# A change to a kernel

A Trainium2 kernel in Tile. Each change is traced through the code before it is run; then its result is given, and at the end why.

## The inputs

From the reference program:

~~~python
D_MODEL = 1024
BATCH = 1
SEQ = 2048
DEPTH = 1
MIX_W = D_MODEL
POOL_W = MIX_W // 2
POOL_GROUPS = 4
POOL_GC = POOL_W // POOL_GROUPS
POOL_WINDOWS = (2, 4, 8, 16)
RWKV_C = MIX_W - POOL_W
HEAD_N = 64
N_HEAD = RWKV_C // HEAD_N
DECAY_LORA = 64
ICLR_LORA = 64
GATE_LORA = 128
SHIFT_COLS = 3 * RWKV_C + DECAY_LORA + ICLR_LORA + GATE_LORA
IN_COLS = POOL_W + SHIFT_COLS
D_FF = ((8 * D_MODEL // 3 + 255) // 256) * 256
RMS_EPS = 1e-6
GN_EPS = 64e-5
kernel_name = "hybrid_pool_rwkv7_adaln_block"
_drawn_inputs = setup_inputs
def setup_inputs(seed: int = 0) -> dict:
    key = jax.random.key(seed)
    ks = iter(jax.random.split(key, 32))
    f32 = jnp.float32
    nrm = lambda shape, s: jax.random.normal(next(ks), shape, f32) * s
    uni = lambda shape, lo, hi: jax.random.uniform(next(ks), shape, f32, lo, hi)
    L, D, C = DEPTH, D_MODEL, RWKV_C
    return {
        "x": nrm((BATCH, SEQ, D), 1.0),
        "c": nrm((BATCH, D), 1.0),
        "ada_w": nrm((L, D, 6 * D), D ** -0.5),
        "ada_b": nrm((L, 6 * D), 0.02),
        "norm1_g": 1.0 + nrm((L, D), 0.02),
        "w_in": nrm((L, D, IN_COLS), D ** -0.5),
        "mu_shift": uni((L, SHIFT_COLS), 0.05, 0.95),
        "pool_w": nrm((L, POOL_GROUPS, POOL_GC, POOL_GC), POOL_GC ** -0.5),
        "pool_scale": 1.0 + nrm((L, POOL_W), 0.1),
        "w0": uni((L, C), -6.0, -1.0),
        "w_decay_up": nrm((L, DECAY_LORA, C), 0.5 * DECAY_LORA ** -0.5),
        "a0": nrm((L, C), 0.1),
        "w_iclr_up": nrm((L, ICLR_LORA, C), 0.5 * ICLR_LORA ** -0.5),
        "w_gate_up": nrm((L, GATE_LORA, C), GATE_LORA ** -0.5),
        "k_k": 0.85 + nrm((L, C), 0.02),
        "k_a": 1.0 + nrm((L, C), 0.02),
        "r_k": nrm((L, C), 0.1),
        "lnx_w": 1.0 + nrm((L, C), 0.02),
        "lnx_b": nrm((L, C), 0.02),
        "w_out": nrm((L, MIX_W, D), MIX_W ** -0.5),
        "norm2_g": 1.0 + nrm((L, D), 0.02),
        "w_ffn_gu": nrm((L, D, 2 * D_FF), D ** -0.5),
        "w_ffn_down": nrm((L, D_FF, D), D_FF ** -0.5),
        "final_g": 1.0 + nrm((D,), 0.02),
    }
def setup_inputs(seed=0):
    import zlib
    import numpy as np
    out = dict(_drawn_inputs(seed))
    spreads = {}
    factors = {'norm1_g': 4.846,
     'w_decay_up': 10.176,
     'a0': 5.698,
     'k_a': 3.525,
     'lnx_w': 200.0,
     'lnx_b': 200.0,
     'norm2_g': 20.513,
     'final_g': 24.374,
     'pool_scale': 6.029,
     'k_k': 64.0}
    for name, (base, spread) in spreads.items():
        noise = np.random.default_rng([zlib.crc32(name.encode()), seed]).standard_normal(out[name].shape)
        drawn = base * np.exp(spread * noise) if base else spread * noise
        out[name] = __import__('jax').numpy.asarray(drawn.astype(out[name].dtype))
    for name, factor in factors.items():
        out[name] = (out[name] * factor).astype(out[name].dtype)
    return out
~~~

## The kernel

This version passes the check below. Parts that the changes do not touch are left out, as marked.

~~~python
import math
import concourse.bass as bass
import concourse.tile as tile
from concourse import mybir
F32 = mybir.dt.float32
F32R = mybir.dt.float32r
AF = mybir.ActivationFunctionType
ALU = mybir.AluOpType
PSUM = bass.MemoryType.PSUM
DRAM = bass.MemoryType.DRAM
D = 1024
T = 2048
KT = D // 128
TB = 512
NB = T // TB
CH = 64
NC = TB // CH
FT = 22
NZ = 18
WINS = (2, 4, 8, 16)
DEC = -0.5 * math.exp(-0.5)
COLS = {}
_o = 0
for _n, _w in (
    ("c", 8), ("n1", 8), ("n2", 8), ("fg", 8), ("ab", 48), ("mu", 14), ("ps", 4), ("w0", 4), ("a0", 4),
    ("kk", 4), ("ka", 4), ("rk", 4), ("lw", 4), ("lb", 4),
):
    COLS[_n] = (_o, _w)
    _o += _w
NCOLS = _o
CONSTS = {}
_o = 0
for _n, _w in (("id", 128), ("gm", 128), ("sm", 512), ("ic", 64)):
    CONSTS[_n] = (_o, _w)
    _o += _w
NCONST = _o
# ... lines 37 to 49 stand in the diff
    nc = tc.nc
    V, S, G, P, Q = nc.vector, nc.scalar, nc.gpsimd, nc.tensor, nc.sync
    dram = tc.alloc_tile_pool(name="dram", bufs=1, space=DRAM)
    keep = tc.alloc_tile_pool(name="keep", bufs=1)
    wp = tc.alloc_tile_pool(name="wp", bufs=1)
    col = keep.tile([128, NCOLS], F32, name="col")
    Q.dma_start(col, io["cols"])
    cst = keep.tile([128, NCONST], F32, name="cst")
    Q.dma_start(cst, io["consts"])
    def C(n):
        o, w = CONSTS[n]
        return cst[:, o : o + w]
    def K(n, i=None):
        o, w = COLS[n]
        return col[:, o : o + w] if i is None else col[:, o + i : o + i + 1]
    ident = C("id")
    one1 = keep.tile([128, 1], F32, name="one1")
    G.memset(one1, 1.0)
    sums = keep.tile([128, 3, 128], F32R, name="sums")
    raw = wp.tile([128, 8, 128], F32, tag="w", bufs=6, name="sums0")
    Q.dma_start(raw[:, 0:2, :], io["sums"])
    S.copy(sums[:, 0:2, :], raw[:, 0:2, :])
    S.activation(sums[:, 2, :], ident, AF.Identity, bias=1.0, scale=0.0)
    bd, cmat = sums[:, 0, :], sums[:, 1, :]
    ones = sums[:, 2, :].bitcast(F32)
    sel = keep.tile([128, 4, 40], F32R, name="sel")
    Q.dma_start(raw[:, 6:8, :], io["sel"])
    S.copy(sel.rearrange("p a h -> p (a h)"), raw[:, 6:8, :].rearrange("p a b -> p (a b)")[:, 0:160])
    selT = keep.tile([128, 4, 128], F32R, name="selT")
    Q.dma_start(raw[:, 2:6, :], io["selT"])
    S.copy(selT, raw[:, 2:6, :])
# ... lines 81 to 87 left out
    dPM = [dram.tile([128, 4, TB], F32, name=f"dPM{b}") for b in range(NB)]
    dX2 = [dram.tile([128, KT, TB], F32, name=f"dX2{b}") for b in range(NB)]
    pcs = keep.tile([128, NB * NC, 4], F32, name="pcs")
    dWI = [dram.tile([2, 128, 8, 128], F32, name=f"dWI{ct}") for ct in range(NZ)]
    def wload(src, n=8):
        raw = wp.tile([128, 8, 128], F32, tag="w", bufs=6, name="wraw")
        Q.dma_start(raw[:, :n, :], src)
        return raw
    def wpair():
        return (wp.tile([128, 8, 128], F32R, tag="w", bufs=6, name=name) for name in ("whi", "wlo"))
    def wsplit(raw, n=8, keep_in=None):
        hi, lo = wpair()
        S.copy(hi[:, :n, :], raw[:, :n, :])
        V.tensor_tensor(lo[:, :n, :], raw[:, :n, :], hi[:, :n, :].bitcast(F32), op=ALU.subtract)
        if keep_in is not None:
            for i, t in enumerate((hi, lo)):
                Q.dma_start(keep_in[i], t.bitcast(F32))
        return hi, lo
    def wsplit_kept(kept):
        hi, lo = wpair()
        for i, t in enumerate((hi, lo)):
            Q.dma_start(t.bitcast(F32), kept[i])
        return hi, lo
    def weights():
        srcs = []
        for b in range(NB):
            pool, first, then = [0, 1, 2, 3], [16, 17, 8, 9, 10, 11], [q + ct for ct in range(4) for q in (4, 12)]
# ... lines 115 to 129 stand in the diff
            with tc.high_priority(offset=100 if n_done > 1 else 2):
                ahead = make()
            if cur:
                yield cur
        yield ahead
    def split_one(src, n, of):
        if of and of[1]:
            return wsplit_kept(dWI[of[0]])
        return wsplit(wload(src, n), n, dWI[of[0]] if of else None)
    def strassen_parts(f):
        own = {}
        def split_pair(src, n):
            hi, lo = (four(F32R, "gw") if n == 2 else two(F32R, [128, 1, 4, 128], "gw") for _ in range(2))
            S.copy(hi, src)
            V.tensor_tensor(lo, src, hi.bitcast(F32), op=ALU.subtract)
            return hi, lo
        def halves(raw):
            return raw.rearrange("p (h k) m -> p h k m", h=2)
        def gate():
            own["g"], own["u"] = halves(wload(io["w_gu"][f])), halves(wload(io["w_gu"][FT + f]))
            return split_pair(own["g"], 2)
        def pair():
            return halves(wp.tile([128, 8, 128], F32, tag="w", bufs=6, name="ws"))
# ... lines 153 to 178 stand in the diff
    def parts(pool, tag, src, bufs, n=TB, eng=None):
        hi = pool.tile([128, n], F32R, tag=tag, name="hi", bufs=bufs)
        lo = pool.tile([128, n], F32R, tag=tag, name="lo", bufs=bufs)
        S.copy(hi, src)
        (eng or V).tensor_tensor(lo, src, hi.bitcast(F32), op=ALU.subtract)
        return hi, lo
    def zero_rows(hl):
        S.activation(hl, C("sm")[:, 0 : hl.shape[1]], AF.Copy, scale=0.0)
    def stack(hl, src):
        S.copy(hl, src)
        V.tensor_tensor(hl[0:8], src[0:8], hl[0:8].bitcast(F32), op=ALU.subtract)
    eps = keep.tile([128, 2], F32, name="eps")
    G.memset(eps[:, 0:1], 1e-6)
    G.memset(eps[:, 1:2], 64e-5)
    cact = keep.tile([128, 8], F32, name="cact")
    th8 = keep.tile([128, 8], F32, name="th8")
    S.activation(th8, K("c"), AF.Tanh, scale=0.5)
    V.scalar_tensor_tensor(th8, th8, 1.0, K("c"), op0=ALU.add, op1=ALU.mult)
    V.tensor_scalar(cact, th8, 0.5, None, op0=ALU.mult)
    omm = keep.tile([128, 14], F32, name="omm")
    V.tensor_scalar(omm, K("mu"), -1.0, 1.0, op0=ALU.mult, op1=ALU.add)
    halves = keep.tile([128, 16], F32, name="halves")
    w0h, a0h, kah, kao = (halves[:, 4 * i : 4 * i + 4] for i in range(4))
    V.tensor_scalar(w0h, K("w0"), 0.5, None, op0=ALU.mult)
    V.tensor_scalar(a0h, K("a0"), 0.5, None, op0=ALU.mult)
    V.tensor_scalar(kah, K("ka"), 0.5, None, op0=ALU.mult)
    V.tensor_scalar(kao, K("ka"), -0.5, 1.0, op0=ALU.mult, op1=ALU.add)
    mod = keep.tile([128, 48], F32, name="mod")
    gs = keep.tile([128, 16], F32, name="gs")
    G1, G2 = gs[:, 0:8], gs[:, 8:16]
    def ada_steps(acc, psum, ptag, pbufs, j, tile_of):
        for k in range(KT):
            w = tile_of(k)
            if k == 0:
                V.tensor_scalar(acc, w, cact[:, k : k + 1], None, op0=ALU.mult)
            else:
                V.scalar_tensor_tensor(acc, w, cact[:, k : k + 1], acc, op0=ALU.mult, op1=ALU.add)
            yield
        ps = psum.tile([128, TB], F32, tag=ptag, name="ada", bufs=pbufs)
        for m in range(8):
            P.matmul(ps[:, m : m + 1], acc[:, m * 128 : m * 128 + 128], one1, start=True, stop=True)
        V.tensor_tensor(mod[:, 8 * j : 8 * j + 8], ps[:, 0:8], K("ab")[:, 8 * j : 8 * j + 8], op=ALU.add)
    def rms_scale(pool, psum, ptag, pbufs, xs, last=False):
        acc = pool.tile([128, TB], F32, tag="rs", name="acc", bufs=1)
        sums = [acc]
        for k in range(KT):
            if k == 0:
                S.square(acc, xs[k])
            else:
                sq = pool.tile([128, TB], F32, tag="nt", name="sq", bufs=2)
                S.square(sq, xs[k])
                if last and k == KT - 1:
                    sums.append(sq)
                else:
                    G.tensor_tensor(acc, acc, sq, op=ALU.add)
        ps = lambda: psum.tile([128, TB], F32, tag=ptag, name="ms", bufs=pbufs)
        r4, ps = rms_column(sums, ps()), ps()
        rms_spread(r4, ps, None if last else acc)
        return ps if last else acc
    def rms_column(sums, ps):
        for j in range(4):
            for i, s in enumerate(sums):
                P.matmul(ps[:, j : j + 1], s[:, 128 * j : 128 * j + 128], one1, start=i == 0, stop=i + 1 == len(sums))
        r4 = keep.tile([128, 4], F32, tag="r4", name="r4", bufs=7)
        S.activation(r4, ps[:, 0:4], AF.Sqrt, bias=eps[:, 0:1], scale=1.0 / D)
        V.reciprocal(r4, r4)
        return r4
    def rms_spread(r4, ps, rs):
        for j in range(4):
            P.matmul(ps[:, 128 * j : 128 * j + 128], r4[:, j : j + 1].to_broadcast([128, 128]), ident, start=True, stop=True)
        if rs is not None:
            S.copy(rs, ps)
    def norm(xs, rs, gain):
        for k in range(KT):
            V.scalar_tensor_tensor(xs[k], xs[k], gain[:, k : k + 1], rs, op0=ALU.mult, op1=ALU.mult)
    def split(xs, shift, hh, hl):
        with tc.high_priority(offset=400):
            for k in range(KT):
                sh = shift[:, k : k + 1]
                S.activation(hh[k], xs[k], AF.Identity, bias=sh)
                V.scalar_tensor_tensor(hl[k], xs[k], sh, hh[k].bitcast(F32), op0=ALU.add, op1=ALU.subtract)
    def invert(pool, N, e):
        W = pool.tile([128, 32, 32], F32, tag="W", name="W", bufs=1)
        G.memset(W, 0.0)
        G.memset(W.rearrange("p a b -> p (a b)")[:, 0:1024:33], 1.0)
        for t in range(31, 0, -1):
# ... lines 265 to 273 left out
            e.tensor_tensor(W[:, 0:t, t:32], W[:, 0:t, t:32], tv, op=ALU.add)
        return W
    pe0 = tc.alloc_tile_pool(name="pe0", bufs=1, reuse_waits="tile")
    p0 = tc.alloc_tile_pool(name="p0", bufs=1, reuse_waits="tile")
    r0 = tc.alloc_tile_pool(name="r0", bufs=1, side="right", reuse_waits="tile")
    ps0 = tc.alloc_tile_pool(name="ps0", bufs=1, space=PSUM)
    psr = tc.alloc_tile_pool(name="psr", bufs=1, side="right", space=PSUM)
    turn = [0]
    def load_x(b):
        xs = []
        for k in range(KT):
            xt = pe0.tile([128, TB], F32, tag="xt", name="xt", bufs=8)
            Q.dma_start(xt, io["xT"][k, :, b * TB : (b + 1) * TB])
            xs.append(xt)
        return xs
    def ada_load(j, tags):
        get = []
        for tag in tags:
            bufs = {"zk": 4, "tmp": 4, "hh": KT, "hl": KT}.get(tag)
            if bufs:
                pool = p0 if bufs == 4 else r0
                get += [[pool.tile([128, 512], F32, tag=tag, name="adaw", bufs=bufs) for _ in range(4)] for _ in range(bufs // 4)]
# ... lines 296 to 299 left out
        for h in range(2):
            for k in range(KT):
                Q.dma_start(get[h][k], io["ada"][j, k][:, 4 * h : 4 * h + 4, :].rearrange("p a b -> p (a b)"))
        return get
    def ada_first(j, get):
        acc = pe0.tile([128, 1024], F32, tag="W", name="aacc", bufs=1)
        for h in range(2):
            a = acc[:, 512 * h : 512 * h + 512]
            ps = ps0.tile([128, TB], F32, tag="lo", name="ada", bufs=2)
            for m in range(4):
                P.matmul(ps[:, m : m + 1], get[h][0][:, m * 128 : m * 128 + 128], cact[:, 0:1], start=True, stop=True)
            for k in range(1, KT):
# ... lines 312 to 314 left out
                else:
                    V.scalar_tensor_tensor(a, t, cact[:, k : k + 1], a, op0=ALU.mult, op1=ALU.add)
            for m in range(4, 8):
                P.matmul(ps[:, m : m + 1], a[:, m * 128 - 512 : m * 128 - 384], one1, start=True, stop=True)
            c = slice(8 * j + 4 * h, 8 * j + 4 * h + 4)
            V.tensor_tensor(mod[:, c], ps[:, 0:4], K("ab")[:, c], op=ALU.add)
            V.tensor_tensor(mod[:, c], ps[:, 4:8], mod[:, c], op=ALU.add)
            if j == 1:
                g = slice(4 * h, 4 * h + 4)
                V.scalar_tensor_tensor(G1[:, g], mod[:, c], 1.0, K("n1")[:, g], op0=ALU.add, op1=ALU.mult)
# ... lines 325 to 327 left out
    rs = rms_scale(pe0, ps0, "lo", 2, xs)
    norm(xs, rs, G1)
    with tc.high_priority(offset=30):
        ada_first(0, shift1)
    def ada_rest():
        acc = pe0.tile([128, 1024], F32, tag="W", name="aacc", bufs=1)
        yield from ada_steps(acc, ps0, "lo", 2, 2, lambda k: wload(io["ada"][2, k]).rearrange("p a b -> p (a b)"))
    def ada_parts(j, acc_tile, w_tile, psum, n):
        for h in range(8 // n):
            acc = acc_tile()
            for k in range(KT):
                w = w_tile()
                Q.dma_start(w, io["ada"][j, k][:, n * h : n * h + n, :].rearrange("p a b -> p (a b)"))
                if k == 0:
                    V.tensor_scalar(acc, w, cact[:, k : k + 1], None, op0=ALU.mult)
                else:
                    V.scalar_tensor_tensor(acc, w, cact[:, k : k + 1], acc, op0=ALU.mult, op1=ALU.add)
                yield
            ps = psum()
            for m in range(n):
                P.matmul(ps[:, m : m + 1], acc[:, m * 128 : m * 128 + 128], one1, start=True, stop=True)
            c = slice(8 * j + n * h, 8 * j + n * h + n)
            V.tensor_tensor(mod[:, c], ps[:, 0:n], K("ab")[:, c], op=ALU.add)
    def ada_second():
        for j in (4, 3):
            yield from ada_parts(
                j,
                lambda: box["qn"].tile([128, 256], F32, tag="aacc", name="aacc", bufs=1),
                lambda: box["qn"].tile([128, 256], F32, tag="adaw", name="adaw", bufs=2),
                lambda: psr.tile([128, TB], F32, tag="mm", name="ada", bufs=2),
                2,
            )
        V.scalar_tensor_tensor(G2, mod[:, 32:40], 1.0, K("n2"), op0=ALU.add, op1=ALU.mult)
    rest = ada_rest()
    zv = p0.tile([128, 4, 64], F32, tag="tmp", name="zv", bufs=4)
    G.memset(zv, 0.0)
    Q.dma_start(dV[:, :, 0:64], zv)
    carry = [p0.tile([128, 16], F32, name=f"carry{i}") for i in range(2)]
    halo = [r0.tile([128, 4, 16], F32, name=f"halo{i}") for i in range(2)]
    G.memset(carry[0], 0.0)
    G.memset(halo[0], 0.0)
# ... lines 369 to 371 left out
    for b in range(NB):
        hh, hl = ([r0.tile([128, TB], F32R, tag=tag, name=tag, bufs=KT) for _ in range(KT)] for tag in ("hh", "hl"))
        split(xs, mod[:, 0:8], hh, hl)
        def project(ct, b=b):
            w = next(stream)
# ... lines 377 to 388 left out
        def shifted(ct, tag, bufs=1):
            j = ct - 4
            ps = project(ct)
            t1 = tmp_tile("t1")
# ... lines 393 to 400 left out
        def pool_out(g, b=b):
            pm = psr.tile([128, TB], F32, tag="mm", name="pm", bufs=2)
# ... lines 403 to 437 left out
        S.activation(xg, xg, AF.Tanh, scale=0.5)
        V.tensor_scalar(xg, xg, 0.5, 0.5, op0=ALU.mult, op1=ALU.add)
# ... lines 440 to 452 left out
        for ct in range(4):
            zk = shifted(8 + ct, "zk", 4)
            sq = tmp_tile("sqk")
# ... lines 456 to 465 left out
        if b + 1 < NB:
            xs = load_x(b + 1)
            rs = rms_scale(pe0, ps0, "lo", 2, xs)
# ... lines 469 to 473 left out
        N = p0.tile([128, 32, 32], F32, name="N")
        for ct in range(4):
# ... lines 476 to 507 left out
            P.matmul(pn, selT[:, ct, :], nkp, start=True, stop=True)
            V.scalar_tensor_tensor(kn, zk, K("kk", ct), pn, op0=ALU.mult, op1=ALU.mult)
# ... lines 510 to 515 left out
            Q.dma_start(dAR[b][:, :, ct, :].rearrange("c p t -> p c t"), ar2)
            q = p0.tile([128, TB], F32, name="q")
            S.activation(q, tha, AF.Identity, bias=kao[:, ct : ct + 1], scale=kah[:, ct : ct + 1])
            V.tensor_tensor(q, q, zk, op=ALU.mult)
            V.scalar_tensor_tensor(kn, tha, 1.0, kn, op0=ALU.add, op1=ALU.mult)
# ... lines 521 to 524 left out
            G.tensor_tensor(bh, bk2, pp[:, :, CH : CH + 1].to_broadcast([128, NC, 128]), op=ALU.mult)
            Q.dma_start(dBH[b][:, :, ct, :].rearrange("c p t -> p c t"), bh)
            V.scalar_tensor_tensor(q, zr, K("rk", ct), q, op0=ALU.mult, op1=ALU.mult)
            bonus = parts(p0, "hl2", q, 2, eng=G)
            if ct % 2 == 0:
                gm = p0.tile([128, 2, NC, 2, 128], F32, name="gm")
            for hf in range(2):
                ps = [ps0.tile([128, 4, 128], F32, tag="gr", name="gr", bufs=2) for _ in range(2)]
                with tc.high_priority(offset=100):
                    for c in range(4):
                        for par in range(2):
                            r = slice(64 * par, 64 * par + 64)
                            turned = P.matmul(
                                ps[par][:, c, :], bk2[r, 4 * hf + c, :], ar2[r, 4 * hf + c, :], start=True, stop=True
                            )
                if hf == 0:
                    pb = small_psum("pb")
                    with tc.issue_after(turned.ins):
# ... lines 543 to 545 left out
                    Q.dma_start(dBV[b][:, ct, :], bv)
                for par in range(2):
                    V.tensor_tensor(gm[:, ct % 2, 4 * hf : 4 * hf + 4, par, :], ps[par], gmask, op=ALU.mult)
            Q.dma_start(
                dGM[b][:, :, ct].rearrange("c p a t -> p c (a t)"), gm[:, ct % 2].rearrange("p c a t -> p c (a t)")
            )
            if ct % 2 == 1:
                g5 = gm.rearrange("p x c a t -> p (x c a) t")
                for bi in range(2):
                    q0 = 64 * bi + 32 * (ct // 2)
                    r = slice(32 * bi, 32 * bi + 32)
                    last = V.transpose(N[q0 : q0 + 32, :, :], g5[r, :, r].rearrange("p u t -> p t u"))
        if b == 0:
            Q.dma_start(dN[0], invert(pe0, N, V))
        else:
            Q.dma_start(dN[b], N)
    for _ in rest:
        pass
# ... lines 564 to 573 left out
    G.memset(Sb[0], 0.0)
    G.memset(Sb[1], 0.0)
    for tag, shape, bufs in (("N1", [128, 32, 32], 1), ("W", [128, 32, 32], 1), ("itmp", [128, 256], 1), ("m11", [32, 4, NC, 2, 32], 2)):
        for _ in range(bufs):
            pe1.tile(shape, F32, tag=tag, name=tag, bufs=bufs)
    MT = pe1.tile([128, 4, NC, 2, 64], F32, name="MT", bufs=1)
    for i in range(2):
        G.memset(MT[64 * i + 32 : 64 * i + 64].rearrange("p a c h t -> p (a c h) t")[:, :, 0:32], 0.0)
    def diagonals(b):
        N = pe1.tile([128, 32, 32], F32, tag="N1", name="N1", bufs=1)
        Q.dma_start(N, dN[b])
        W = invert(pe1, N, G) if b else N
        yield
# ... lines 587 to 589 left out
        mm = m11.rearrange("p a c h t -> p (a c h) t")
        for g in range(2):
            us = slice(32 * g, 32 * g + 32)
            for bi in range(2):
# ... lines 594 to 599 left out
                yield
            V.transpose(mm[:, us, :].rearrange("p u j -> p j u"), W[32 * g : 32 * g + 32])
            yield
    def chunk(b, c, m11, yh, yl):
# ... lines 604 to 608 left out
        Q.dma_start(g, dGM[b][c].rearrange("p x a t -> p (x a) t"))
        a = p1.tile([128, 4, 128], F32, tag="car", name="car")
        Q.dma_start(a, dAR[b][c])
        bh = p1.tile([128, 4, 128], F32, tag="cbh", name="cbh")
        Q.dma_start(bh, dBH[b][c])
        v = p1.tile([128, 4, 128], F32, tag="cv", name="cv")
        Q.dma_start(v, dV[:, :, cc * CH : cc * CH + 128])
        qs = p1.tile([128, 8, 32], F32, tag="qs", name="qs")
        ps = ps1.tile([128, 8, 32], F32, tag="gr", name="pq", bufs=1)
        for h in range(8):
            P.matmul(ps[hi, h, :], g[0:32, h, 32:64], m11[:, h // 2, c, h % 2, :], start=True, stop=True)
        S.copy(qs[hi], ps[hi])
        ps = ps1.tile([128, 8, 32], F32, tag="gr", name="pq2", bufs=1)
        for h in range(8):
            P.matmul(ps[lo, h, :], qs[hi, h, :], MT[hi, h // 2, c, h % 2, 32:64], start=True, stop=True)
        S.copy(MT[lo, :, c, :, 32:64], ps[lo].rearrange("p (a h) t -> p a h t", h=2))
        uv = p1.tile([128, 8, 64], F32, tag="uv", name="uv")
        ps = ps1.tile([128, 4, 128], F32, tag="tr", name="trv")
        for pr in range(4):
            P.transpose(ps[:, pr, :], v[:, pr, :], ident)
        S.copy(uv[64:128].rearrange("p h i -> p (h i)"), ps[64:128].rearrange("p a b -> p (a b)"))
        bt = p1.tile([128, 8, 64], F32, tag="bt", name="bt")
        ps = ps1.tile([128, 4, 128], F32, tag="tr", name="trb")
        for pr in range(4):
            P.transpose(ps[:, pr, :], bh[:, pr, :], ident)
        S.copy(bt.rearrange("p h i -> p (h i)"), ps.rearrange("p a b -> p (a b)"))
        pss = p1.tile([128, 4, 64], F32, tag="pss", name="pss")
        for par in range(2):
            r = slice(64 * par, 64 * par + 64)
            G.tensor_tensor(pss[r], sb[r, :, r], pcs[r, cc, :].unsqueeze(2).to_broadcast([64, 4, 64]), op=ALU.mult)
        with tc.high_priority(offset=100):
            px = ps1.tile([128, 8, 64], F32, tag="px", name="px")
            for h in range(8):
                box["first"] = P.matmul(px[o : o + 64, h, :], g[64:128, h, 0:64], uv[64:128, h, :], start=h == 0, stop=False, skip_group_check=True)
            for pr in range(4):
                P.matmul(
# ... lines 645 to 650 left out
            for h in range(8):
                P.matmul(pu[0:64, h, :], mt[:, h // 2, c, h % 2, :], xx[o : o + 64, h, :], start=True, stop=True)
            S.copy(uv[0:64], pu[0:64])
            pn = ps1.tile([128, 4, 64], F32, tag="us", name="pn")
            for h in range(8):
                r = slice(64 * (h % 2), 64 * (h % 2) + 64)
                P.matmul(pn[r, h // 2, :], bt[:, h, :], uv[:, h, :], start=True, stop=True)
            for par in range(2):
                r = slice(64 * par, 64 * par + 64)
                box["add"] = V.tensor_tensor(sn[r, :, r], pn[r], pss[r], op=ALU.add)
        py = ps1.tile([128, 4, 64], F32, tag="py", name="py")
        for pr in range(4):
            P.matmul(py[:, pr, :], sb[:, pr, :], a[:, pr, 64:128], start=pr == 0, stop=False, skip_group_check=True)
        for h in range(8):
            r = slice(64 * (h % 2), 64 * (h % 2) + 64)
            P.matmul(py[r, h // 2, :], uv[:, h, :], g[:, h, 64:128], start=False, stop=h >= 6, skip_group_check=True)
        t = slice(c % 4 * CH, c % 4 * CH + CH)
        S.copy(yh[:, :, t], py)
        V.tensor_tensor(yl[:, :, t], py, yh[:, :, t].bitcast(F32), op=ALU.subtract)
    HB = TB // 2
    def into(hi, lo, t):
        S.copy(hi, t)
        V.tensor_tensor(lo, t, hi.bitcast(F32), op=ALU.subtract)
    def mixer_norm(b, hf, yh, yl, mh, ml):
        cols = slice(hf * HB, hf * HB + HB)
        def all4(name):
            return box["qn"].tile([128, 4, HB], F32, tag=name, name=name, bufs=1)
        bv, gg, ce, sq = all4("bv1"), all4("gg1"), all4("ce1"), all4("sq1")
        Q.dma_start(bv, dBV[b][:, :, cols])
        Q.dma_start(gg, dG[b][:, :, cols])
        for c2 in (slice(0, 2), slice(2, 4)):
# ... lines 682 to 684 left out
            S.square(sq[:, c2, :], pc)
        hi = box["qn"].tile([128, 4, HB], F32R, tag="sqh", name="sqh", bufs=1)
        lo = box["qn"].tile([128, 4, HB], F32R, tag="sql", name="sql", bufs=1)
        into(hi, lo, sq)
        pv = ps1.tile([40, HB], F32, tag="gn", name="pv", bufs=1)
        for ct in range(4):
            P.matmul(pv, sel[:, ct, :], hi[:, ct, :], start=ct == 0, stop=False)
            P.matmul(pv, sel[:, ct, :], lo[:, ct, :], start=False, stop=ct == 3)
        sd = box["qn"].tile([40, HB], F32, tag="sd", name="sd", bufs=1)
        S.activation(sd, pv, AF.Sqrt, bias=eps[0:40, 1:2], scale=1.0 / 64)
        for t in (slice(0, 128), slice(128, 256)):
            V.reciprocal(sd[:, t], sd[:, t])
        stack(sp[0:40], sd)
        for c2 in (0, 2):
            pb = ps1.tile([128, 2, HB], F32, tag="gn", name="pr", bufs=1)
            for ct in (c2, c2 + 1):
                P.matmul(pb[:, ct - c2, :], selT[:, ct, :], sp, start=True, stop=True)
            for ct in (c2, c2 + 1):
                x = ce[:, ct, :]
                V.scalar_tensor_tensor(x, x, K("lw", ct), pb[:, ct - c2, :], op0=ALU.mult, op1=ALU.mult)
# ... lines 705 to 742 stand in the diff
    inv = {}
    second = ada_second()
    with tc.issue_after(last.ins):
        for _ in diagonals(0):
            pass
    for b in range(NB):
        steps = diagonals(b + 1) if b + 1 < NB else iter(())
        for hf in range(2):
            yh = p1y.tile([128, 4, HB], F32R, tag="yh", name="yh")
            yl = p1y.tile([128, 4, HB], F32R, tag="yl", name="yl")
            for c in range(4 * hf, 4 * hf + 4):
                chunk(b, c, inv[b], yh, yl)
                with tc.issue_after(box["add"].ins):
                    for _ in range((1, 0, 0, 2, 2, 2, 0, 0)[c]):
                        next(steps, None)
                if b == 0 and hf == 0:
                    next(last_pool_mixer)
                elif c + 1 < 4 * hf + 4:
                    out_after(b * NC + c)
                if b * NC + c >= 6:
                    with tc.issue_after(box["add"].ins):
                        for _ in range(3):
                            next(second, None)
            if b == 0 and hf == 0:
                next(last_pool_mixer, None)
                r0.release()
                r1 = box["q"] = tc.alloc_tile_pool(name="r1", bufs=1, side="right", reuse_waits="tile")
                r1n = box["qn"] = tc.alloc_tile_pool(name="r1n", bufs=1, side="right", reuse_waits="tile")
# ... lines 771 to 777 stand in the diff
    for _ in second:
        pass
    ps1.release()
    r1n.release()
    p1y.release()
    p1.release()
    pe1.release()
    p2 = box["p2"] = tc.alloc_tile_pool(name="p2", bufs=1, reuse_waits="tile")
    ps2 = tc.alloc_tile_pool(name="ps2", bufs=1, space=PSUM, reuse_waits="tile")
    dA = [dram.tile([2, 128, TB], F32, name=f"dA{f}") for f in range(FT)]
    NAMES = ("b11", "b21", "b22", "t1", "t2", "t3", "t4")
# ... lines 789 to 795 stand in the diff
            r = p2.tile([128, TB], F32, tag="rs", name="rs", bufs=2)
# ... lines 797 to 802 stand in the diff
                x = q[i, j] = temp("x2t")
                kk = k + 4 * i
                Q.dma_start(x, dX2[2 * s + j][:, kk, :])
                V.scalar_tensor_tensor(x, x, G2[:, kk : kk + 1], rs[j], op0=ALU.mult, op1=ALU.mult)
                S.activation(x, x, AF.Identity, bias=mod[:, 24 + kk : 25 + kk])
            row = {}
            def halves_of(n, t):
# ... lines 810 to 829 stand in the diff
                P.matmul(
                    ps, w[e][:, i, k, :], ops[k][name][x], start=start and k == 0 and n == 0, stop=k == 3 and n == 2,
                    skip_group_check=True,
                )
    def gate_up(f, ops):
        a, d, b = psum("ga"), psum("gd"), psum("gb")
        w = next(stream)
        product(a, w, 0, ops, "b11", True)
# ... lines 838 to 850 stand in the diff
        product(d, w, 0, ops, "b22", False)
        V.tensor_tensor(g1, d, g1, op=ALU.add)
        product(a, w, 1, ops, "t3", False)
        V.tensor_tensor(up1, a, up1, op=ALU.add)
        w = next(stream)
        yield
        product(a, w, 0, ops, "t4", False)
        for j, (g, up) in enumerate(((g1, up1), (g0, a))):
            th = temp("th")
            S.activation(th, g, AF.Tanh, scale=0.5)
            V.scalar_tensor_tensor(th, th, 1.0, g, op0=ALU.add, op1=ALU.mult)
            V.scalar_tensor_tensor(th, th, 0.5, up, op0=ALU.mult, op1=ALU.mult)
            Q.dma_start(dA[f][1 - j], th)
    def halves_of_a(s):
        ahead = None
        for b in range(2):
            for f in range(FT):
                cur = ahead
                with tc.high_priority(offset=100):
                    t = two(F32, [128, TB], "ar")
                    Q.dma_start(t, dA[f][b])
                    a = four(F32R, "a").rearrange("p h k m -> p h (k m)")
                    ahead = a[:, 0], a[:, 1]
                    into(*ahead, t)
                if cur:
                    yield cur
# ... lines 877 to 928 stand in the diff
            unit = gate_up(f, ops)
# ... lines 930 to 937 stand in the diff
                next(gate_row, None)
# ... lines 939 to 949 stand in the diff
        5,
        lambda: p2.tile([128, TB], F32, tag="rs", name="aacc", bufs=2)[:, 0:256],
        lambda: p3.tile([128, 256], F32, tag="adaw", name="adaw", bufs=2),
        lambda: psr.tile([128, TB], F32, tag="mm", name="ada", bufs=2),
# ... lines 954 to 973 stand in the diff
    psr.release()
    wp.release()
    keep.release()
    dram.release()
def layouts(i):
    import numpy as np
    f = np.float32
    def cols(a, n):
        return np.asarray(a, f).reshape(n, 128).T
    w_in = np.asarray(i["w_in"], f)[0].reshape(KT, 128, NZ, 128).transpose(2, 1, 0, 3)
    w_gu = np.asarray(i["w_ffn_gu"], f)[0].reshape(KT, 128, 2 * FT, 128).transpose(2, 1, 0, 3)
    w_out = np.asarray(i["w_out"], f)[0].reshape(KT, 128, KT, 128).transpose(2, 1, 0, 3)
    w_dn = np.asarray(i["w_ffn_down"], f)[0].reshape(FT, 128, KT, 128)
    ada = np.asarray(i["ada_w"], f)[0].reshape(KT, 128, 6, 8, 128).transpose(2, 0, 1, 3, 4)
    lora = np.concatenate(
        [
            np.pad(np.asarray(i["w_decay_up"], f)[0], ((0, 64), (0, 0))),
            np.pad(np.asarray(i["w_iclr_up"], f)[0], ((64, 0), (0, 0))),
# ... lines 992 to 995 left out
    parts = [
        ("c", i["c"]), ("n1", i["norm1_g"]), ("n2", i["norm2_g"]), ("fg", i["final_g"]), ("ab", i["ada_b"]),
# ... lines 998 to 1003 left out
    same = (s[:, None] // 64) == (t[None, :] // 64)
# ... lines 1005 to 1016 left out
    return {
        "xT": np.asarray(i["x"], f)[0].T.reshape(KT, 128, T),
        "ada": ada, "cols": allcols, "consts": consts, "sums": np.stack([blk, eye - blk / f(64)], axis=1),
        "sel": np.pad(sel.reshape(128, 160), ((0, 0), (0, 96))).reshape(128, 2, 128),
        "selT": np.pad(sel.transpose(2, 1, 0), ((0, 88), (0, 0), (0, 0))), "w_in": w_in, "w_out": w_out, "w_gu": w_gu, "w_dn": w_dn,
        "lora": lora.reshape(128, 12, 128), "poolw": np.asarray(i["pool_w"], f)[0].transpose(1, 0, 2),
    }
def kernel(**inputs):
# ... lines 1025 to 1027 left out
    arrays = {k: np.ascontiguousarray(v, dtype=np.float32) for k, v in layouts(inputs).items()}
    nc = bacc.Bacc("TRN2", target_bir_lowering=False, num_devices=1)
    io = {k: nc.dram_tensor(k, a.shape, F32, kind="ExternalInput").ap() for k, a in arrays.items()}
    io["outT"] = nc.dram_tensor("outT", (KT, 128, T), F32, kind="ExternalOutput").ap()
    with tile.TileContext(nc, schedule_with_timeline_sim=True) as tc:
        build(tc, io)
    r = run_bass_kernel_spmd(nc, [arrays], core_ids=[0])
    return np.ascontiguousarray(np.asarray(r.results[0]["outT"]).reshape(D, T).T).reshape(1, T, D)
~~~

## The check

Each version is built for the chip and then run in the instruction-level simulator with its race detector on. The run must end, and the outputs must be finite and agree with the reference within bounds. A version can fail by a data race, a semaphore race, a deadlock, NaN or inf, wrong values, a read of memory that it has not written, or a refusal by the build. The simulator fills memory that was never written with NaN and refuses most reads of bytes that still belong to an earlier tile. Tile gives a tile its slot at its first write; tiles of one tag take their slots in the order in which the code first writes them, while other ready work may be reordered; a deadlock over slots is found when the kernel is built.

## Change 1, to the kernel above

~~~diff
--- before.py
+++ after.py
@@ -37,13 +37,13 @@
 def out_plan():
     left = [[(part, b, m) for b in range(NB) for m in range(KT)] for part in range(2)]
     plan = {c: [left[part].pop(0) for part in range(2) for _ in range(OUT_COUNTS[part].get(c, 0))] for c in range(4, 32)}
-    plan["pool"], plan["rest"] = left
+    plan["rest"] = left[0] + left[1]
     return plan
 def spread(n, lo, hi):
     return {c: (n * (c - lo + 1)) // (hi - lo) - (n * (c - lo)) // (hi - lo) for c in range(lo, hi)}
 OUT_COUNTS = (
-    {**spread(10, 4, 12), **spread(8, 12, 20), **spread(6, 20, 32)},
-    {**spread(8, 10, 17), **spread(8, 18, 25), **spread(8, 26, 32)},
+    {**spread(9, 4, 12), **spread(7, 12, 22)},
+    {**spread(8, 10, 17), **spread(8, 18, 24), **spread(8, 24, 29)},
 )
 OUT_PLAN = out_plan()
 def build(tc, io):
@@ -115,15 +115,13 @@
             srcs += [(io["w_in"][ct], 8, ct, b) for ct in (first + pool + then if b + 1 < NB else first + then + pool)]
         def out(units):
             return [(io["w_out"][m][:, 4 * part : 4 * part + 4, :], 4) for part, _, m in units]
-        for key, units in OUT_PLAN.items():
-            if key != "rest":
-                srcs += out(units)
-        srcs += out(OUT_PLAN["rest"])
+        for units in OUT_PLAN.values():
+            srcs += out(units)
         todo = [(lambda src=src, n=n, of=of: split_one(src, n, of)) for src, n, *of in srcs]
         for _ in range(NB // 2):
             for f in range(FT):
                 todo += strassen_parts(f)
-            todo += [(lambda src=io["w_dn"][f]: wsplit(wload(src))) for _ in range(2) for f in range(FT)]
+            todo += [(lambda src=io["w_dn"][f]: wsplit(wload_four(src))) for _ in range(2) for f in range(FT)]
         ahead = None
         for n_done, make in enumerate(todo):
             cur = ahead
@@ -153,26 +151,30 @@
         def s12():
             g, u = own["g"], own["u"]
             t = own["s"] = pair()
-            G.tensor_tensor(t[:, 0], u[:, 0], u[:, 1], op=ALU.add)
-            G.tensor_tensor(t[:, 1], t[:, 0], g[:, 0], op=ALU.subtract)
+            V.tensor_tensor(t[:, 0], u[:, 0], u[:, 1], op=ALU.add)
+            V.tensor_tensor(t[:, 1], t[:, 0], g[:, 0], op=ALU.subtract)
             return split_pair(t, 2)
         def s43():
             g, u = own["g"], own["u"]
             t = pair()
-            G.tensor_tensor(t[:, 0], g[:, 1], own["s"][:, 1], op=ALU.subtract)
-            G.tensor_tensor(t[:, 1], g[:, 0], u[:, 0], op=ALU.subtract)
+            V.tensor_tensor(t[:, 0], g[:, 1], own["s"][:, 1], op=ALU.subtract)
+            V.tensor_tensor(t[:, 1], g[:, 0], u[:, 0], op=ALU.subtract)
             return split_pair(t, 2)
         return [gate, s12, s43, lambda: split_pair(own["u"][:, 1:2], 1)]
     box = {}
     stream = weights()
     def four(dt, name):
         return box["p2"].tile([128, 2, 4, 128], dt, tag="four", name=name, bufs=7)
+    def wload_four(src):
+        raw = four(F32, "wraw").rearrange("p h k m -> p (h k) m")
+        Q.dma_start(raw, src)
+        return raw
     def two(dt, shape, name):
         return box["p3"].tile(shape, dt, tag="two", name=name, bufs=4)
     def mm3(ps, w, x, start, stop):
         P.matmul(ps, w[0], x[0], start=start, stop=False)
         P.matmul(ps, w[0], x[1], start=False, stop=False)
-        P.matmul(ps, w[1], x[0], start=False, stop=stop)
+        box["mm"] = P.matmul(ps, w[1], x[0], start=False, stop=stop)
     def mm2(ps, w, x):
         P.matmul(ps, w, x[0], start=True, stop=False)
         P.matmul(ps, w, x[1], start=False, stop=True)
@@ -705,38 +707,45 @@
                 V.scalar_tensor_tensor(x, x, K("lb", ct), bv[:, ct, :], op0=ALU.add, op1=ALU.add)
         V.tensor_tensor(ce, ce, gg, op=ALU.mult)
         into(mh[:, :, cols], ml[:, :, cols], ce)
-    rwkv_part, pool_part = {}, {}
+    rwkv_part, pool_part, done = {}, {}, set()
     box["r4"] = {}
+    def rms_of_done():
+        b = box.pop("squares", None)
+        if b is not None:
+            box["r4"][b] = rms_column([box["acc"]], psr.tile([128, TB], F32, tag="mm", name="ms0", bufs=2))
     def out_proj(units):
-        for part, b, m in units:
+        for i, (part, b, m) in enumerate(units):
+            if i == 1 or m == 0:
+                rms_of_done()
             if part == 0 and m == 0:
-                mh = box["q"].tile([128, 4, TB], F32R, tag="mph", name="mph", bufs=1)
-                ml = box["q"].tile([128, 4, TB], F32R, tag="mpl", name="mpl", bufs=1)
-                pool_part[b] = mh, ml
+                pool_part[b] = [[box["q"].tile([128, TB], F32R, tag="mp", name="mp", bufs=8) for _ in range(4)] for _ in range(2)]
                 for g in range(4):
-                    t = box["q"].tile([128, TB], F32, tag="xr", name="pm", bufs=4)
-                    Q.dma_start(t, dPM[b][:, g, :])
-                    into(mh[:, g, :], ml[:, g, :], t)
+                    t = box["q"].tile([128, TB], F32, tag="pm", name="pm", bufs=2)
+                    with tc.high_priority(offset=100):
+                        Q.dma_start(t, dPM[b][:, g, :])
+                        into(pool_part[b][0][g], pool_part[b][1][g], t)
             mh, ml = (rwkv_part if part else pool_part)[b]
             w = next(stream)
-            xr = box["q"].tile([128, TB], F32, tag="xr", name="xr", bufs=4)
-            Q.dma_start(xr, dX2[b][:, m, :] if part else io["xT"][m, :, b * TB : (b + 1) * TB])
+            second = (1 - part, b, m) in done
+            done.add((part, b, m))
+            xr = box["q"].tile([128, TB], F32, tag="xr", name="xr", bufs=3)
+            Q.dma_start(xr, dX2[b][:, m, :] if second else io["xT"][m, :, b * TB : (b + 1) * TB])
             ps = psr.tile([128, TB], F32, tag="mm", name="po", bufs=2)
             for k in range(4):
-                mm3(ps, (w[0][:, k, :], w[1][:, k, :]), (mh[:, k, :], ml[:, k, :]), k == 0, k == 3)
+                mm3(ps, (w[0][:, k, :], w[1][:, k, :]), (mh[k], ml[k]), k == 0, k == 3)
             V.scalar_tensor_tensor(
                 xr, ps, mod[:, 16 + m : 17 + m], xr, op0=ALU.mult, op1=ALU.add
             )
             Q.dma_start(dX2[b][:, m, :], xr)
-            if part:
+            if second:
                 if m == 0:
                     box["acc"] = box["q"].tile([128, TB], F32, tag="acc0", name="acc0", bufs=1)
-                sq = box["q"].tile([128, TB], F32, tag="sq0", name="sq0", bufs=1) if m else box["acc"]
+                sq = box["q"].tile([128, TB], F32, tag="pm", name="sq0", bufs=2) if m else box["acc"]
                 S.square(sq, xr)
                 if m:
-                    G.tensor_tensor(box["acc"], box["acc"], sq, op=ALU.add)
+                    V.tensor_tensor(box["acc"], box["acc"], sq, op=ALU.add)
                 if m == KT - 1:
-                    box["r4"][b] = rms_column([box["acc"]], psr.tile([128, TB], F32, tag="mm", name="ms0", bufs=2))
+                    box["squares"] = b
     def out_after(cc):
         with tc.issue_after(box["first"].ins):
             out_proj(OUT_PLAN[cc])
@@ -771,7 +780,7 @@
             if hf == 0:
                 mh = r1.tile([128, 4, TB], F32R, tag="mh", name="mh", bufs=1)
                 ml = r1.tile([128, 4, TB], F32R, tag="ml", name="ml", bufs=1)
-                rwkv_part[b] = mh, ml
+                rwkv_part[b] = [[t[:, k, :] for k in range(4)] for t in (mh, ml)]
             mixer_norm(b, hf, yh, yl, mh, ml)
             if (b, hf) != (0, 0):
                 out_after(b * NC + 4 * hf + 3)
@@ -789,7 +798,7 @@
     def psum(name):
         return ps2.tile([128, TB], F32, tag="gu", name=name, bufs=6)
     def temp(name):
-        return p2.tile([128, TB], F32, tag="t", name=name, bufs=7)
+        return p2.tile([128, TB], F32, tag="t", name=name, bufs=6)
     def operands(s):
         rs = []
         for b in (2 * s, 2 * s + 1):
@@ -797,6 +806,7 @@
             rms_spread(box["r4"][b], psr.tile([128, TB], F32, tag="mm", name="ms", bufs=2), r)
             rs.append(r)
         ops = []
+        yield ops
         for k in range(4):
             q = {}
             for i, j in ((0, 0), (0, 1), (1, 1), (1, 0)):
@@ -810,20 +820,20 @@
                 pool = p2 if k < 3 else box["p3"]
                 row[n] = tuple(pool.tile([128, TB], F32R, tag=f"{n}{k}{e}", name=n, bufs=1) for e in "hl")
                 into(*row[n], t)
-            def less(n, x, y, eng=V):
+            def less(n, x, y):
                 t = temp("tt")
-                eng.tensor_tensor(t, x, y, op=ALU.subtract)
+                V.tensor_tensor(t, x, y, op=ALU.subtract)
                 halves_of(n, t)
                 return t
             halves_of("b11", q[0, 0])
             t1 = less("t1", q[0, 1], q[0, 0])
-            less("t3", q[1, 1], q[0, 1], G)
+            less("t3", q[1, 1], q[0, 1])
             halves_of("b22", q[1, 1])
             t2 = less("t2", q[1, 1], t1)
             halves_of("b21", q[1, 0])
             less("t4", q[1, 0], t2)
             ops.append(row)
-            yield ops
+            yield
     def product(ps, w, i, ops, name, start):
         for k in range(4):
             for n, (e, x) in enumerate(((0, 0), (0, 1), (1, 0))):
@@ -838,13 +848,13 @@
         yield
         g0 = temp("g0")
         S.copy(g0, a)
-        w2 = next(stream)
-        product(d, w2, 0, ops, "t1", True)
+        product(b, w, 1, ops, "b21", True)
+        V.tensor_tensor(g0, b, g0, op=ALU.add)
+        w = next(stream)
+        product(d, w, 0, ops, "t1", True)
         up1 = temp("up1")
         S.copy(up1, d)
-        product(b, w, 1, ops, "b21", True)
-        V.tensor_tensor(g0, b, g0, op=ALU.add)
-        product(a, w2, 1, ops, "t2", False)
+        product(a, w, 1, ops, "t2", False)
         g1 = temp("g1")
         S.copy(g1, a)
         w = next(stream)
@@ -877,52 +887,62 @@
         yield ahead
     def mm_bank(name):
         return psr.tile([128, TB], F32, tag="mm", name=name, bufs=2)
-    def down(b, acts, before):
+    def mm_bank(name):
+        return psr.tile([128, TB], F32, tag="mm", name=name, bufs=2)
+    def down(b, acts, before, make=None):
         ps = [psum("dn") for m in range(6)] + [mm_bank("dn")]
         hl, ws, x3 = [], [], []
         last = b + 1 == NB
+        apart = FT - 2 if last else FT
         def products(m, f):
             mm3(ps[m], (ws[f][0][:, m, :], ws[f][1][:, m, :]), hl[f], f == 0, f == FT - 1)
         for f in range(FT):
             ws.append(next(stream))
             hl.append(next(acts))
-            if f < FT - 2:
-                for m in range(KT - (f < 3)):
+            if f < apart:
+                for m in range(KT - (f < 2)):
                     products(m, f)
-            if f == 2:
-                before()
+            if f == 1:
+                with tc.issue_after(box["mm"].ins):
+                    next(before, None)
                 ps.append(mm_bank("dn"))
-                for i in range(3):
+                for i in range(2):
                     products(KT - 1, i)
+            elif f > 2:
+                with tc.issue_after(box["mm"].ins):
+                    next(before, None)
+            if make and f in (4, 7, 10, 13):
+                next(make)
+            if f == 15:
+                for m in range(KT):
+                    x3.append(temp("x3") if m < 6 else p3.tile([128, TB], F32, tag="x7", name="x3", bufs=2))
+                    Q.dma_start(x3[m], dX2[b][:, m, :])
         acc = p2.tile([128, TB], F32, tag="rs", name="acc", bufs=2)
         sums = [acc]
         for m in range(KT):
-            products(m, FT - 2)
-            products(m, FT - 1)
+            for f in range(apart, FT):
+                products(m, f)
             with tc.high_priority(offset=100):
-                xr = two(F32, [128, TB], "xr2")
-                Q.dma_start(xr, dX2[b][:, m, :])
-                o = temp("x3") if m < 7 else p3.tile([128, TB], F32, tag="x7", name="x3", bufs=1)
-                V.scalar_tensor_tensor(o, ps[m], mod[:, 40 + m : 41 + m], xr, op0=ALU.mult, op1=ALU.add)
-            x3.append(o)
+                V.scalar_tensor_tensor(x3[m], ps[m], mod[:, 40 + m : 41 + m], x3[m], op0=ALU.mult, op1=ALU.add)
             sq = two(F32, [128, TB], "sq") if m else acc
-            S.square(sq, o)
+            S.square(sq, x3[m])
             if m and last and m == KT - 1:
                 sums.append(sq)
             elif m:
-                G.tensor_tensor(acc, acc, sq, op=ALU.add)
-        banks = [mm_bank("ms") for _ in range(1 + last)]
-        def last_norm():
-            rms_spread(rms_column(sums, banks[0]), banks[-1], None if last else acc)
-            rs = banks[-1] if last else acc
-            for m in range(KT):
-                if last and m == KT - 1:
-                    V.scalar_tensor_tensor(x3[m], x3[m], K("fg", m), rs, op0=ALU.mult, op1=ALU.mult)
-                else:
-                    S.activation(x3[m], x3[m], AF.Copy, scale=K("fg", m))
-                    (G if m % 3 == 2 and not last else V).tensor_tensor(x3[m], x3[m], rs, op=ALU.mult)
-                Q.dma_start(io["outT"][m, :, b * TB : (b + 1) * TB], x3[m])
-        return last_norm
+                V.tensor_tensor(acc, acc, sq, op=ALU.add)
+        return last_norm(b, x3, acc, sums, [mm_bank("ms") for _ in range(1 + last)])
+    def last_norm(b, x3, acc, sums, banks):
+        last = len(banks) > 1
+        rms_spread(rms_column(sums, banks[0]), banks[-1], None if last else acc)
+        rs = banks[-1] if last else acc
+        for m in range(KT):
+            yield
+            if last and m == KT - 1:
+                V.scalar_tensor_tensor(x3[m], x3[m], K("fg", m), rs, op0=ALU.mult, op1=ALU.mult)
+            else:
+                S.activation(x3[m], x3[m], AF.Copy, scale=K("fg", m))
+                V.tensor_tensor(x3[m], x3[m], rs, op=ALU.mult)
+            Q.dma_start(io["outT"][m, :, b * TB : (b + 1) * TB], x3[m])
     def units(s, ops, earlier):
         before = None
         for f in range(FT):
@@ -930,8 +950,8 @@
             next(unit)
             if before:
                 next(before, None)
-            else:
-                earlier()
+            for _ in range(1 if f == 0 else 2):
+                next(earlier, None)
             next(unit)
             before = unit
             if s == 0 and f >= 2:
@@ -939,11 +959,18 @@
                 next(gate_row, None)
         next(before, None)
     make = operands(0)
-    out_proj(OUT_PLAN["pool"])
-    rows, n = OUT_PLAN["rest"], len(OUT_PLAN["rest"])
-    for i in range(3):
+    rows = OUT_PLAN["rest"]
+    with tc.issue_after(box["first"].ins):
+        out_proj(rows[:8])
+    with tc.issue_after(box["add"].ins):
+        ops = next(make)
         next(make)
-        out_proj(rows[n * i // 3 : n * (i + 1) // 3])
+        out_proj(rows[8:16])
+    next(make)
+    out_proj(rows[16:20])
+    next(make)
+    out_proj(rows[20:])
+    rms_of_done()
     r1.release()
     p3 = box["p3"] = tc.alloc_tile_pool(name="p3", bufs=1, side="right", reuse_waits="tile")
     gate_row = ada_parts(
@@ -954,20 +981,23 @@
         2,
     )
     with tc.high_priority(offset=300):
-        ops = next(make)
-    later = lambda: None
+        next(make)
+    later = iter(())
     for s in range(2):
         units(s, ops, later)
-        later = lambda: None
+        later = iter(())
+        make = None
         if s == 0:
             for _ in gate_row:
                 pass
-            for ops in operands(1):
-                pass
+            make = operands(1)
+            ops = next(make)
         acts = halves_of_a(s)
         for b in (2 * s, 2 * s + 1):
-            later = down(b, acts, later)
-    later()
+            later = down(b, acts, later, make)
+            make = None
+    for _ in later:
+        pass
     p3.release()
     p2.release()
     ps2.release()
~~~

### Trace

1. Hunks in order.
- `out_plan`/`OUT_COUNTS`: new unit counts; "pool" is folded into "rest".
- `weights`: one loop over the plan; `w_dn` is loaded through `wload_four` (tag `four`).
- Strassen sums move from G to V. `mm3` records `box["mm"]`.
- `out_proj`: tags `mp` (8), `pm` (2), `xr` 4→3, a `done` set, deferred `rms_of_done`; `rwkv_part` becomes lists of slices.
- `temp` 7→6. `operands` yields `ops` first, then once per k.
- `gate_up`: the b21 product comes before the second `next(stream)`.
- `down`: m=7 is held back for two trips, x3 is prefetched at f=15, `last_norm` becomes a generator, operands(1) is made inside. `units` and the tail are rewired.

2. Plan counts. Part 0: 9+7=16 units, leaving 16 (b=2, b=3). Part 1: 8+8+8=24, leaving 8 (b=3). `rest` has 24: rows[:8] are part 0 of b=2, rows[8:16] part 0 of b=3, rows[16:24] part 1 of b=3. `srcs` follows `OUT_PLAN.values()`, keys 4..31 then rest, and `out_after` is called in ascending cc. The weight stream and its consumers agree.

3. Does a "second" unit ever precede its first? For b=0, part 0 runs at cc 4..11 and part 1 at 10..16 (m=0 at 10, m=7 at 16). For b=1, `spread(9,4,12)` gives two units at cc 11, the second being b=1 m=0; `spread(7,12,22)` puts m=1..7 at 13,14,16,17,19,20,21. Part 1 has m=0@18, 1@19, 2,3@20, 4@21, 5@22, 6,7@23. Each comes after its part 0. For b=2, part 1 at 24..28 is first, so it reads `xT`; rows[:8] is then second and reads `dX2`. b=3 is part 0 first. `second = (1 - part, b, m) in done` resolves each rightly, and every b has its second units in order m=0..7, so `acc0` starts at m=0.

4. Is `squares` lost or overwritten? Set to 0 at cc 16; cc 17 has one unit (m=4), no flush; cc 18 has m=0, so `rms_of_done()` runs before the new `acc0`. Set to 1 at cc 23, flushed at cc 24 (m=0). Set to 2 after rows[:8], flushed at rows[8]. Set to 3 after rows[20:], flushed by the explicit call. `operands(0)` reads `box["r4"][0]` and `[1]`, both present; `operands(1)` reads 2 and 3, also present. `r4` has 7 buffers; these four are made after the four of the first phase, and the later ones reuse spent slots.

5. Is rwkv data read after its slot is taken? `mh`/`ml` have bufs=1. Tile (1) is written after chunk 11, in code before the b=0 readers at cc 12..16. The new tile's first write has to wait for them. Those readers need chunk 16's `first` matmul, which comes before any `yh` write of chunk 16 and does not need `mixer_norm(1,0)`. The b=0 range is unchanged at 10..16, b=1 ends at 23 instead of 24, and b=2 ends at 28 instead of 31. The wait shrinks, so no cycle appears here.

6. `mp` and `pm`. Eight `mp` tiles per b; the b=1 set is written at cc 11 after b=0 m=7 was issued in the same list, so its slots come from readers earlier in the code. The `pm` order is loads, then `sq0` of later units; nothing earlier waits on something later. Bytes per partition in r1, beside the unchanged `mh`/`ml`: old 16+8+2+2 KiB (mph/mpl, xr, sq0, acc0); new 16+4+6+2. Equal. p2 loses 2 KiB (`t`), p3 gains 2 KiB (`x7`).

7. `wload_four`: the view is [128,8,128], matching `w_dn[f]`; p2 exists before the stream reaches it. In `down`, f=1 holds hi/lo for f=0, 1 and the prefetched 2: six `w` slots. f=3's pair, made at f=2, needs f=0's slots, whose last readers `products(KT - 1, 0)` are emitted at f=1. `four` then has a0, a1, a2 plus short-lived raws, within 7. For b=3 the last two weights wait, with nothing behind them.

8. PSUM `mm` in `down`: ps[6] is written at f=0 in one bank; at f=1 `next(before)` writes `ms` in the other, which S.copy reads out; ps[7] follows in that bank. Program order matches first-write order. The Trainium skill's PSUM page says `first_mm` clears bits over the whole bank and written quadrants; each accumulating `dn` group has a bank to itself, so nothing is cleared. In `gate_up`, `a`, `d` and `b` are separate banks; reading `a` between groups and continuing with start False keeps the sum b11+t2.

9. `last_norm` trips. In `down`, next at f=1 reaches the first yield, then f=3..10 handle m=0..7. x3 is taken afresh at f=15: six temps and two `x7`. `make` runs at f=4,7,10,13, four yields after `ops`, so four rows, and its temps finish before 15. Its `rs` tiles are spent before `acc`. Per k: four x2t, t1, t3 fill six; t2 needs a slot, and q[0,0] has had its last reader (t1). t4 takes another freed one.

10. Does `units(1)` deadlock on `t`? x3 of b=1 owns all six temps. At f=0 one `next(earlier)` only does the rms part; g0, up1, g1 are asked for before rows m=0.. are emitted at f=1..4 (counts 1,3,5,7,9, so all finish). g0's write must wait for x3[0]'s output DMA, later in the code. Those rows need x3, `acc` and K("fg") only, and take no new slot behind g0; their ms bank does not wait on g0 either. They are ready work that may run ahead of g0, as the `mh` readers of step 5 do. No cycle: x3 rows → free slots → g0.

11. Edges. `issue_after(box["mm"].ins)` binds only P instructions to an earlier P matmul; `box["first"]` and `box["add"]` are chunk 31's, which depend on none of the rest rows. V for the Strassen sums reads and writes SBUF only. The last norm's `rs` in PSUM is its only PSUM tensor input, and the skill's PSUM page allows VectorE one.

12. k=3 of `operands(0)` runs after `p3` is allocated, as its row needs `box["p3"]`. Each `dX2` read follows its stores, ordered by Tile's tracking of the DRAM tile.

13. Weighing: no wrong index, missing r4 or unwritten read was found. The riskiest access is g0 in `units(1)` taking an x3 slot freed by later-coded rows, closed by `for _ in range(1 if f == 0 else 2): next(earlier, None)` emitting rows that wait on nothing of g0. If something fails, a build-time slot deadlock is likeliest. The forecast is a pass.

Verdict before the run: it passes the check (chance of passing: 83 in 100).

### Result

The version passed the check.

## Why change 1 passed

A near version deadlocked:

~~~text
DeadlockException: Deadlock detected!
Tile x3_19792 (needed by I-19793, InstDMACopy from kernel.py::919) is waiting for a slot of tag 'x7' of pool 'p3' (bufs=2); all of that tag's slots are held by x3_16026, x3_16028.
Tile g0_16303 (needed by I-16304, InstTensorCopy from kernel.py::850) is waiting for a slot of tag 't' of pool 'p2' (bufs=6); all of that tag's slots are held by x3_16014, x3_16016, x3_16018, x3_16020, x3_16022, x3_16024.
Tile gw_16460 (needed by I-16462, InstTensorTensor from kernel.py::142) is waiting for a slot of tag 'four' of pool 'p2' (bufs=7); all of that tag's slots are held by gw_16275, gw_16276, gw_16321, gw_16322, gw_16403, gw_16404, gw_16459.
[cut]
~~~

From that version to this one:

~~~diff
--- before.py
+++ after.py
@@ -850,5 +850,5 @@
         S.copy(g0, a)
         product(b, w, 1, ops, "b21", True)
-        box["g0"] = V.tensor_tensor(g0, b, g0, op=ALU.add)
+        V.tensor_tensor(g0, b, g0, op=ALU.add)
         w = next(stream)
         product(d, w, 0, ops, "t1", True)
@@ -951,10 +951,7 @@
             if before:
                 next(before, None)
-            if f == 0:
+            for _ in range(1 if f == 0 else 2):
                 next(earlier, None)
             next(unit)
-            with tc.issue_after(box["g0"].ins):
-                for _ in range(2):
-                    next(earlier, None)
             before = unit
             if s == 0 and f >= 2:
~~~

The likeliest break is the handover of tag `t` at the start of `units(1)`. Six `x3` tiles from `down(1)` hold all six `t` slots until their output DMAs. Those DMAs need the V `tensor_tensor` rows of `last_norm`, which the code emits only at f=1 to f=4, after the first `g0` asks for a slot.

This works because the rows carry no edge to `g0`: `for _ in range(1 if f == 0 else 2): next(earlier, None)` is a plain call. They need only `x3`, `acc` and `K("fg", m)`, and take no new `t` slot, so Tile may run them before the waiting `g0` copy.

The near version ran two rows per unit inside `with tc.issue_after(box["g0"].ins):`. `box["g0"]` was the V add into `g0`, so by the code's `issue_after` each V row was queued behind that add. The add needs `g0` written, `g0` needs a slot, the slot needs an `x3` released, and that release needs a row. The message names this link: `g0_16303` waits while the six `t` slots are held by `x3_16014` to `x3_16024`. The `x7` and `four` lines are likely work stuck behind it. The deadlock is found in the build, so nothing reaches a chip.

The trace in hindsight. The forecast was right. Step 10 decided it: it asked about exactly this slot and closed it with the plain `next(earlier, None)` loop. Its counts 1, 3, 5, 7, 9 recount correctly, nine calls being enough for eight rows. Step 5 leaves out one late b=0 reader: `out_after(b * NC + 4 * hf + 3)` follows `mixer_norm`, so part 1 m=1 at cc 11 is also coded after tile (1), and the readers run from cc 11 to 16. The plan counts 16, 24 and 24 and both 28 KiB totals in step 6 also recount correctly. Step 5 leans on left-out lines of `chunk` and on the wait shrinking; the pass settles its slot order. It also settles the `w`, `four`, `mm` and `t` orders of steps 7 to 9 in the build and simulator. The near version's edge was not foreseen in the trace, only its absence used.

To carry over. When a deferred generator frees the slots that a new unit needs, check that no ordering edge, such as `issue_after`, ties the freeing instructions behind an instruction that waits for one of those slots.
